# A change to a kernel

A Trainium2 kernel in Tile for eight cores. Each change is traced through the code before it is run; then its result is given, and at the end why.

## The inputs

From the reference program:

~~~python
D_MODEL = 1024
BATCH = 1
SEQ = 2048
DEPTH = 1
N_META = 16
BLOCK = 128
PAD = BLOCK - N_META
HEAD_DIM = 64
SB_HEADS = 8
SB_WIDTH = SB_HEADS * HEAD_DIM
SWA_Q_HEADS = 16
SWA_KV_HEADS = 2
SWA_GROUP = SWA_Q_HEADS // SWA_KV_HEADS
SWA_WIDTH = SWA_Q_HEADS * HEAD_DIM
SWA_KV_WIDTH = SWA_KV_HEADS * HEAD_DIM
WINDOW = 128
ROPE_THETA = 10000.0
RMS_EPS = 1e-6
SPLITS = (SB_WIDTH, SB_WIDTH, SB_WIDTH, SWA_WIDTH, SWA_KV_WIDTH, SWA_KV_WIDTH, SB_WIDTH, SWA_WIDTH, D_MODEL, D_MODEL)
IN_COLS = sum(SPLITS)
kernel_name = "hybrid_stickbreak_swa_sink_gated"
_drawn_inputs = setup_float32
def setup_float32(seed: int = 0) -> dict:
    key = jax.random.key(0)
    ks = jax.random.split(key, 10)
    f32 = jnp.float32
    x = jax.random.normal(ks[0], (BATCH, SEQ, D_MODEL), f32)
    meta_tokens = jax.random.normal(ks[1], (N_META, D_MODEL), f32)
    norm_gain = 1.0 + 0.02 * jax.random.normal(ks[2], (DEPTH, D_MODEL), f32)
    w_in = jax.random.normal(ks[3], (DEPTH, D_MODEL, IN_COLS), f32) * D_MODEL ** -0.5
    w_branch_sb = jax.random.normal(ks[4], (DEPTH, SB_WIDTH, D_MODEL), f32) * SB_WIDTH ** -0.5
    w_branch_swa = jax.random.normal(ks[5], (DEPTH, SWA_WIDTH, D_MODEL), f32) * SWA_WIDTH ** -0.5
    w_out = jax.random.normal(ks[6], (DEPTH, D_MODEL, D_MODEL), f32) * D_MODEL ** -0.5
    attn_sinks = jax.random.normal(ks[7], (DEPTH, SWA_Q_HEADS), f32)
    final_norm_gain = 1.0 + 0.02 * jax.random.normal(ks[8], (D_MODEL,), f32)
    return {"x": x, "meta_tokens": meta_tokens, "norm_gain": norm_gain, "w_in": w_in,
            "w_branch_sb": w_branch_sb, "w_branch_swa": w_branch_swa, "w_out": w_out,
            "attn_sinks": attn_sinks, "final_norm_gain": final_norm_gain}
def setup_float32(seed=0):
    import zlib
    import numpy as np
    out = dict(_drawn_inputs(seed))
    spreads = {}
    factors = {'meta_tokens': 4.942, 'norm_gain': 8.0, 'attn_sinks': 8.0, 'final_norm_gain': 3.0}
    for name, (base, spread) in spreads.items():
        noise = np.random.default_rng([zlib.crc32(name.encode()), seed]).standard_normal(out[name].shape)
        drawn = base * np.exp(spread * noise) if base else spread * noise
        out[name] = __import__('jax').numpy.asarray(drawn.astype(out[name].dtype))
    for name, factor in factors.items():
        out[name] = (out[name] * factor).astype(out[name].dtype)
    return out
def setup_inputs():
    return {k: jnp.asarray(v).astype(jnp.bfloat16) for k, v in setup_float32(0).items()}
~~~

## The kernel

This version passes the check below. Parts that the changes do not touch are left out, as marked.

~~~python
import numpy as np
import concourse.bass as bass
import concourse.tile as tile
from concourse import mybir
DT = mybir.dt
ALU = mybir.AluOpType
ACT = mybir.ActivationFunctionType
F32, BF16, F16 = DT.float32, DT.bfloat16, DT.float16
GROUPS = [list(range(8))]
NB = 16
T = 2176
PAD = 112
# ... lines 13 to 39 left out
def _plan(ops, pools, lat, pen):
# ... lines 41 to 65 left out
    held, left = {}, {n: len(o["deps"]) for n, o in ops.items()}
    ready = {n: 0.0 for n in ops if not left[n]}
    engines = sorted({a[0] for o in ops.values() for a in o["alt"]})
    at = {e: 0.0 for e in engines}
    at["X"] = 0.0
    table = None
# ... lines 72 to 74 left out
    while done < len(ops):
        while events and events[0][0] <= now + 1e-9:
            t, _, n = heapq.heappop(events)
# ... lines 78 to 87 left out
        while progress:
# ... lines 89 to 101 left out
            if best:
                _, n, e, c = best
# ... lines 104 to 107 left out
                if e == "ACT" and o["table"]:
                    table = o["table"]
# ... lines 110 to 123 left out
def kernel(tc, ins, outs):
# ... lines 125 to 139 left out
    for q in qs:
        R = 128 // q
# ... lines 142 to 144 left out
    offs = np.cumsum([0] + [p_.shape[1] for p_ in parts])
# ... lines 146 to 148 left out
    es = ExitStack()
    with es:
        cst = es.enter_context(tc.tile_pool(name="cst", bufs=1))
# ... lines 152 to 161 stand in the diff
        ew = ecm.enter_context(tc.tile_pool(name="ew", bufs=2))
        xrow = x[0].rearrange("(b r p) d -> p b r d", b=2, r=8)
        xs = [ea.tile([128, 1024], BF16, name=f"xs{i}") for i in range(3)]
        xnp = [ea.tile([128, 1024], F16, name=f"xn{i}") for i in range(3)]
        nc.sync.dma_start(out=xs[1][:], in_=xrow[:, 0, bass.ds(pid, 1), :])
        nc.sync.dma_start(out=xs[2][:], in_=xrow[:, 1, bass.ds(pid, 1), :])
# ... lines 168 to 208 left out
        def nosync(inst, prev):
            tc.add_manual_dep(inst.ins, prev.ins.name, mybir.DependencyInfo(mybir.DependencyClass.NoSync, mybir.DependencyReason.DATA), reason="issue order")
            return inst
        def later_loads(gate0):
# ... lines 213 to 226 left out
            for lo, nb in groups:
                q, R = 8 // nb, 16 * nb
                N = 1024 // q
# ... lines 230 to 234 left out
            for q in qs:
                N, R = 1024 // q, 128 // q
# ... lines 237 to 251 left out
        HI, LO = 9 * 128, 8 * 128
        Ph = [big.tile([128, HI + 1], F32, name=f"Ph{i}") for i in range(2)]
        Pl = [big.tile([128, LO + 1], F32, name=f"Pl{i}") for i in range(2)]
        wh = [big.tile([128, HI], BF16, name=f"wh{i}") for i in range(2)]
        wl = [big.tile([128, LO], BF16, name=f"wl{i}") for i in range(2)]
# ... lines 257 to 265 left out
        def prep_a(i):
            xn = xnp[i]
            ss = sm.tile([128, 1], F32, name="ss")
            nc.scalar.activation(xn[:], xs[i][:], ACT.Square, accum_out=ss[:])
            pst[i] = ss
        def prep_b(i):
# ... lines 272 to 278 stand in the diff
        hs = ExitStack()
        hc = hs.enter_context(tc.collective(replica_groups=GROUPS, shared_outs=[xg[0][:], xg[1][:], KVL[:]], sems=3))
        def head_send(i, dst, src, pat):
            inc = hc.remote_dma_broadcast_einops(dst, src, remote_sem=hc.sems[i], **pat)
            hc.wait_inc(hc.sems[i], inc, acquire=[dst])
        def send_x(g):
            head_send(g, xg[g][:], xT[1 + g][:].rearrange("p k t -> p (k t)"), dict(repeat="R p c -> S p R c"))
        def fold(eng, dst, src, lo, hi):
            for k in range(8):
                if eng is nc.scalar:
                    eng.activation(dst[:, k, lo:hi], src[:, k, lo:hi], ACT.Copy, scale=gkf[:, k:k + 1])
                else:
                    eng.tensor_scalar(dst[:, k, lo:hi], src[:, k, lo:hi], gkf[:, k:k + 1], None, ALU.mult)
# ... lines 292 to 298 stand in the diff
            nc.scalar.copy(raw[:], pk[:, :256])
            t1 = ew.tile([128, 128], F16, name="t1k")
            t2 = ew.tile([128, 128], F16, name="t2k")
            nc.vector.tensor_tensor(t1[:], raw[:, 0:128], csr[:, i, 0, :], ALU.mult)
            rsw = raw[:, 0:128].rearrange("p (g h c) -> p g h c", g=2, h=2)[:, :, ::-1, :]
# ... lines 304 to 307 left out
                nc.vector.tensor_tensor(kr[:, :, d, :], t1[:].rearrange("p (g c) -> p g c", g=2),
                                        t2[:].rearrange("p (g c) -> p g c", g=2), ALU.add)
# ... lines 310 to 316 stand in the diff
                rv = raw[:, 128 + 64 * g:192 + 64 * g]
                if i:
# ... lines 319 to 323 left out
        def kv(kb):
            if kb == 0:
                return KV0
# ... lines 327 to 333 stand in the diff
            return pa
        def proj_qk(g, c):
            c0 = 1024 * g + 512 * c
            pa = t_mm(g, c, 0)
            nc.scalar.copy(QT[0:64, c0:c0 + 512], pa[0:64, :])
            nc.vector.tensor_copy(KT[0:64, 128 + c0:640 + c0], pa[64:128, :])
        def proj_sq(g, c):
            pb = t_mm(g, c, 128)
            raw = ew.tile([128, 512], F16, name="raw")
            nc.scalar.copy(raw[:], pb[:])
            tst[g, c] = raw
        def proj_rope(g, c):
# ... lines 346 to 352 stand in the diff
            t2 = ew.tile([128, 512], F16, name="t2")
            nc.vector.tensor_tensor(t2[:], pr[:], cs[:, 1, sl], ALU.mult)
            nc.vector.tensor_tensor(SQ[0:64, 0, sl], t1[0:64, :], t2[0:64, :], ALU.add)
# ... lines 356 to 362 stand in the diff
                                     start=k == 0, stop=k == 7)
            sg = ew.tile([128, 2, 192], F32, name="sg")
            nc.scalar.activation(sg[:], pa[:, :, 64:256], ACT.Tanh, scale=0.5)
# ... lines 366 to 372 stand in the diff
                nc.tensor.matmul(pa[:, 128:192], xT[0][:, k, :], W[:, k, 256:320], start=k == 0, stop=k == 7)
            nc.vector.tensor_copy(KT[0:64, 0:128], pa[64:128, :128])
            nc.vector.tensor_copy(V[:, 0, :], pa[:, 128:192])
        NQ, RW = 512, 64
        def own_a():
            ss = sm.tile([128, 4], F32, name="ss4")
# ... lines 379 to 385 stand in the diff
            lo = groups[i][0]
# ... lines 387 to 393 stand in the diff
            nc.scalar.copy(xnT[:], pt[:, :4, :])
            own[lo] = (xo, xnT)
        def half(t, k):
            return t[:, k % 4, (k // 4) * RW:(k // 4) * RW + RW]
# ... lines 398 to 404 stand in the diff
                    nc.tensor.matmul(sc[:, 256 * h:256 * h + 256], lq, KVL[:, b % 8 - 1:b % 8 + 1, b // 8, 0:128],
                                     start=True, stop=True)
                else:
                    for s in range(2):
                        nc.tensor.matmul(sc[:, 256 * h + 128 * s:256 * h + 128 * s + 128], lq, kv(b + s)[:, 0:128],
# ... lines 410 to 417 stand in the diff
                for h in range(2):
# ... lines 419 to 431 stand in the diff
                    nc.scalar.activation(pe[:, h, :], sst[b]["smk"][:, h, :], ACT.Exp, bias=nmx[:, i, h:h + 1],
                                         accum_out=den[:, i, h:h + 1])
                sst[b]["pe"] = pe
            nc.scalar.activation(sk[:, :len(bs)], sk[:, :len(bs)], ACT.Exp)
# ... lines 436 to 449 stand in the diff
                        nc.tensor.matmul(po[:, i, 64 * h:64 * h + 64], sst[b]["pT"][:, 2 * h + s, :], kv(b + s)[:, 128:192],
                                         start=s == 0, stop=s == 1)
            sst[bs] = sst[bs] + (po,)
# ... lines 453 to 459 stand in the diff
            for i, b in enumerate(bs):
                for h in range(2):
                    c = slice(64 + 64 * h, 128 + 64 * h)
                    nc.vector.scalar_tensor_tensor(OG[:, b, c], po[:, i, 64 * h:64 * h + 64], rd[:, i, h:h + 1], SZ[:, b, c],
                                                   ALU.mult, ALU.mult)
        bst = {}
        def segs(b):
# ... lines 467 to 469 left out
            return ((nk - n_hi, nk, Ph[i_], wh[i_], HI), (0, nk - n_hi, Pl[i_], wl[i_], LO))
        def sb_z(b, i_):
            bst[b] = {"i": i_}
            nk = b + 2
            for k0, k1, P, w, ext in segs(b):
                off = ext - 128 * (k1 - k0)
                f0 = PAD if k0 == 0 else 0
# ... lines 477 to 483 stand in the diff
                        nc.tensor.matmul(z[:, hi - lo - 128:hi - lo], identb, msb, start=False, stop=True)
                    p0 = off + lo - 128 * k0
                    nc.scalar.activation(P[:, p0:p0 + hi - lo], z[:, :hi - lo], ACT.Sigmoid, scale=-0.125)
        def sb_scan(b):
            prev = None
            for k0, k1, P, w, ext in segs(b):
                off = ext - 128 * (k1 - k0)
                f0 = PAD if k0 == 0 else 0
# ... lines 492 to 495 left out
                prev = P[:, off:off + 1]
        def sb_sub(b):
            for k0, k1, P, w, ext in segs(b):
                off = ext - 128 * (k1 - k0)
                f0 = PAD if k0 == 0 else 0
                nc.gpsimd.tensor_tensor(w[:, f0:128 * (k1 - k0)], P[:, off + f0 + 1:ext + 1], P[:, off + f0:ext], ALU.subtract)
        def sb_trans(b):
            wT = wk.tile([128, 17, 128], BF16, name="wT")
            bst[b]["wT"] = wT
# ... lines 505 to 518 stand in the diff
        def bcast(dst, src, **kw):
            with tc.collective(replica_groups=GROUPS, shared_outs=[dst], sems=1) as cc:
                (recv,) = cc.sems
                inc = cc.remote_dma_broadcast_einops(dst, src, remote_sem=recv, **kw)
                cc.wait_inc(recv, inc, acquire=[dst])
# ... lines 524 to 554 left out
        head_send(2, KVL[:].rearrange("p r b c -> p r (b c)"), KVS[:].rearrange("p r b c -> p r (b c)"),
                  dict(rearrange="R p S c -> S p R c"))
        hs.close()
        nc.gpsimd.tensor_copy(sinkf[:], sink[:])
        ops = {}
# ... lines 560 to 566 stand in the diff
            return [("ACT", 0.833e-3 * n + 0.06), ("DVE", 1.05e-3 * n + 0.07)]
        T_ = {}
        C = 0.53e-3
        def copy(e, dst, src):
            if e == "ACT":
                nc.scalar.copy(dst, src)
            else:
# ... lines 574 to 580 stand in the diff
                nc.tensor.matmul(pa[:, 128:192], xT[0][:, k, :], W[:, k, 256:320], start=k == 0, stop=k == 7)
        op("meta", ("PE", 0.85), meta1, acq=[("pp", "meta")])
        def meta2(e):
            nc.vector.tensor_copy(KT[0:64, 0:128], T_["meta"][64:128, :128])
# ... lines 585 to 591 stand in the diff
        def m1(e):
            raw = T_["k0r"] = ew.tile([128, 256], F16, name="rawk")
            nc.scalar.copy(raw[:], T_["k0"][:, :256])
        op("k0r", ("ACT", 0.27), m1, ["k0"], rel=[("pp", "k0")])
        def m2(e):
            raw = T_["k0r"]
            t1 = ew.tile([128, 128], F16, name="t1k")
            t2 = ew.tile([128, 128], F16, name="t2k")
            nc.vector.tensor_tensor(t1[:], raw[:, 0:128], csr[:, 0, 0, :], ALU.mult)
            nc.vector.tensor_tensor(t2[:].rearrange("p (g h c) -> p g h c", g=2, h=2),
                                    raw[:, 0:128].rearrange("p (g h c) -> p g h c", g=2, h=2)[:, :, ::-1, :],
# ... lines 603 to 605 left out
                nc.vector.tensor_tensor(kr[:, :, d, :], t1[:].rearrange("p (g c) -> p g c", g=2),
                                        t2[:].rearrange("p (g c) -> p g c", g=2), ALU.add)
# ... lines 608 to 614 stand in the diff
        def m4(e):
            copy(e, KB[:, :, 0:128], T_["k0t"][:, 0:2, :])
            nc.sync.dma_start(out=KV0[:], in_=KB[:, bass.ds(pid // 4, 1), :])
        op("k0e", evac(256), m4, ["k0t"], rel=[("pt", "k0t")])
        op("kv0", ("X", 3.0), None, ["k0e"])
        def proj_ops(g, c, done_q, done_s):
# ... lines 621 to 633 left out
            if not done_s:
                def sq(e):
                    T_["sq", i] = t_mm(g, c, 128)
                op(f"sq{g}{c}", ("PE", 4096 * C), sq, acq=[("pp", f"sq{g}{c}")])
                def rw(e):
                    raw = tst[g, c] = ew.tile([128, 512], F16, name="raw")
                    nc.scalar.copy(raw[:], T_["sq", i][:])
                op(f"rw{g}{c}", ("ACT", 0.48), rw, [f"sq{g}{c}"], rel=[("pp", f"sq{g}{c}")], acq=[("raw", f"{g}{c}")])
# ... lines 642 to 648 stand in the diff
            def rx(e):
                t2 = T_["t2", i] = ew.tile([128, 512], F16, name="t2")
                nc.vector.tensor_tensor(t2[:], T_["rp", i][:], cs[:, 1, sl], ALU.mult)
# ... lines 652 to 654 left out
                nc.vector.tensor_tensor(SQ[64:128, 1, sl], t1[64:128, :], t2[64:128, :], ALU.add)
            op(f"S{g}{c}", ("DVE", 1.6), rx, [f"rp{g}{c}"], rel=[("pp", f"rp{g}{c}"), ("raw", f"{g}{c}")])
# ... lines 657 to 663 stand in the diff
                                         start=k == 0, stop=k == 7)
            op(f"R{b}", ("PE", 4096 * C), mm, acq=[("pp", f"R{b}")])
            def th(e):
                sg = T_["sg", b] = ew.tile([128, 2, 192], F32, name="sg")
                nc.scalar.activation(sg[:], T_["R", b][:, :, 64:256], ACT.Tanh, scale=0.5)
            op(f"sg{b}", ("ACT", 0.38), th, [f"R{b}"], acq=[("sg", b)])
            op(f"V{b}", evac32(128), lambda e: copy(e, V[:, b + 1:b + 3, :], T_["R", b][:, :, 0:64]), [f"R{b}"], rel=[("pp", f"R{b}")])
# ... lines 671 to 684 left out
        def sb_ops(b, sl_):
# ... lines 686 to 688 left out
            for s, k0, k1, ext in (("h", nk - n_hi, nk, HI), ("l", 0, nk - n_hi, LO)):
                off = ext - 128 * (k1 - k0)
                f0 = PAD if k0 == 0 else 0
                sigs = []
                for ci, c in enumerate(range(k0, k1, 4)):
                    lo = max(PAD, 128 * c)
                    hi = min(128 * (c + 4), 128 * k1)
# ... lines 696 to 702 stand in the diff
                    deps = {f"Q{b // 8}{b // 4 % 2}"}
                    for kb in range(lo // 128, (hi + 127) // 128):
                        deps.add("meta_e" if kb == 0 else f"K{(kb - 1) // 8}{(kb - 1) // 4 % 2}")
                    acq = [("z", nm)] + ([("P" + s, b)] if ci == 0 else [])
                    if ci:
                        deps.add(f"z{b}{s}0")
# ... lines 709 to 712 left out
                    def sg(e, lo=lo, hi=hi, nm=nm, p0=p0, s=s):
                        P = (Ph if s == "h" else Pl)[sl_["P" + s, b]]
# ... lines 715 to 717 left out
                def sc(e, s=s, ext=ext, off=off, f0=f0):
                    P = (Ph if s == "h" else Pl)[sl_["P" + s, b]]
                    prev = None
                    if s == "l":
                        prev = Ph[sl_["Ph", b]][:, HI - 128 * n_hi:HI - 128 * n_hi + 1]
# ... lines 723 to 726 left out
                op(f"s{b}{s}", ("DVE", 2.1e-3 * n_ + (0.13 if s == "l" else 0.06)), sc, sigs + ([f"s{b}h"] if s == "l" else []),
                   rel=[("Ph", b)] if s == "l" else [])
                def su(e, s=s, ext=ext, off=off, f0=f0, n=128 * (k1 - k0)):
                    P = (Ph if s == "h" else Pl)[sl_["P" + s, b]]
                    w = (wh if s == "h" else wl)[sl_["w" + s, b]]
                    nc.gpsimd.tensor_tensor(w[:, f0:n], P[:, off + f0 + 1:ext + 1], P[:, off + f0:ext], ALU.subtract)
                op(f"u{b}{s}", ("POOL", 2.17e-3 * n_ + 0.1), su, [f"s{b}{s}"], acq=[("w" + s, b)], rel=[("P" + s, b)])
                for c in range(k0, k1, 5):
                    n = min(5, k1 - c)
                    nm = f"t{b}{s}{c}"
# ... lines 737 to 743 stand in the diff
                    first = s == "h" and c == k0
                    op(nm, ("PE", 0.068 * n), tr, [f"u{b}{s}"] + ([] if first else [f"t{b}h{nk - n_hi}"]),
                       [("pt", nm)] + ([("wT", b)] if first else []), [("w" + s, b)])
                    op("e" + nm, evac(128 * n), lambda e, c=c, n=n, nm=nm: copy(e, T_["wT", b][:, c:c + n, :], T_[nm][:, :n, :]),
# ... lines 748 to 754 stand in the diff
            op(f"o{b}", ("DVE", 0.15), lambda e: nc.vector.scalar_tensor_tensor(
                OG[:, b, 0:64], T_["po", b][:, 0, 0:64], 0.5, SZ[:, b, 0:64], ALU.mult, ALU.mult),
               [f"pv{b}", f"SZ{b // 2 * 2}"], rel=[("po", f"b{b}")])
        def sw_ops(b):
            def sc(e):
                sst[b] = {}
                sw_scores(b)
            op(f"c{b}", ("PE", 512 * C + 0.02), sc, ["kvl", f"S{b // 8}{b // 4 % 2}"] + (["kv0"] if b == 0 else []), [("z", f"c{b}")])
# ... lines 763 to 769 stand in the diff
            def cp(e):
                sst[b]["pT"] = wk.tile([128, 4, 128], BF16, name="pT", bufs=3)
                copy(e, sst[b]["pT"][:], T_["pt", b][:, 0:4, :])
            op(f"y{b}", evac(512), cp, [f"r{b}"], [("pT", b)], [("pt", f"r{b}")])
            op(f"q{b}", ("PE", 0.2), lambda e: sw_pv((b,)), [f"y{b}"], [("po", f"s{b}")], [("pT", b)])
            op(f"w{b}", ("DVE", 0.5), lambda e: sw_out((b,)), [f"q{b}", f"SZ{b // 2 * 2}"], rel=[("po", f"s{b}")])
# ... lines 776 to 779 left out
        def oa(e):
            ss = T_["oss"] = sm.tile([128, 4], F32, name="ss4")
            for i, (lo, nb) in enumerate(groups):
                xn = ew.tile([128, NQ], F16, tag=f"xno{i % 2}", name="xno")
                nc.scalar.activation(xn[:], own[lo][:], ACT.Square, accum_out=ss[:, i:i + 1])
# ... lines 785 to 791 stand in the diff
            ms = T_["oms"] = sm.tile([128, 4], F32, name="ms")
            nc.vector.tensor_scalar(ms[:], T_["opq"][:, 0, 0:4], 1.0 / 1024, 1e-6, ALU.mult, ALU.add)
        op("oc", ("DVE", 0.07), oc, ["ob"], rel=[("po", "own")])
        def od(e):
            rs = own["rs"] = sm.tile([128, 4], F32, name="rs")
            nc.gpsimd.tensor_tensor(rs[:], T_["oms"][:], mhalf[:].to_broadcast([128, 4]), ALU.pow)
        op("od", ("POOL", 0.55), od, ["oc"])
        for i, (lo, nb) in enumerate(groups):
            def oe(e, i=i, lo=lo):
                xn = T_["oxn", i] = ew.tile([128, NQ], F16, tag=f"xno{i % 2}", name="xno")
# ... lines 802 to 808 stand in the diff
            def og(e, i=i, lo=lo):
                xnT = big.tile([128, 4, 128], F16, name=f"xnT{lo}")
                copy(e, xnT[:], T_["opt", i][:, :4, :])
                own[lo] = (own[lo], xnT)
            op(f"og{i}", evac(512), og, [f"of{i}"], rel=[("pt", f"of{i}")])
        late_open = []
        wt = {}
        def open_late(e):
            ecm.close()
            late = es.enter_context(tc.tile_pool(name="late", bufs=1, reuse_waits="tile"))
            lt2 = es.enter_context(tc.tile_pool(name="lt2", bufs=2, reuse_waits="tile"))
            late_open.extend([late, lt2])
            wt["Wg0"] = late.tile([128, 8, 1024], BF16, tag="Wg", name="Wg0")
            wt["Ws"] = late.tile([128, 8, 1024], BF16, name="Ws")
            wt["Wo"] = late.tile([128, 8, 1024], BF16, name="Wo")
            wt["Wb"] = late.tile([128, 4, 1024], BF16, name="Wb")
            for lo, nb in groups:
                own[lo] = own[lo] + (late.tile([128, 2, NQ], BF16, name=f"G{lo}"),)
            nc.sync.dma_start(out=wt["Wg0"][:], in_=wv[:, :, O_GSB:O_GSB + 1024])
            nc.sync.dma_start(out=wt["Ws"][:], in_=ins["w_branch_swa"][0].rearrange("(k p) c -> p k c", p=128))
            nc.sync.dma_start(out=wt["Wb"][:], in_=ins["w_branch_sb"][0].rearrange("(k p) c -> p k c", p=128))
# ... lines 830 to 849 stand in the diff
                                             start=k == 0, stop=k == 7)
                op(f"g{w_}{lo}", ("PE", 2.15), gm, [f"Wg{w_}", f"og{i}"], [("pp", f"g{w_}{lo}")])
                op(f"G{w_}{lo}", ("ACT", 0.48), lambda e, w_=w_, lo=lo: nc.scalar.activation(
                    own[lo][2][:, w_, :], T_["G", w_, lo][:], ACT.Tanh, scale=0.5), [f"g{w_}{lo}"], rel=[("pp", f"g{w_}{lo}")])
        ROs = {}
        def fin_ops(i, lo):
            def ex(e):
# ... lines 857 to 869 stand in the diff
                    nc.tensor.transpose(pt[:, c, :], T_["ROb", lo][:, 2 * c:2 * c + 2, :].rearrange("p a c -> p (a c)"), identb[0:RW, 0:RW])
            op(f"f0b{lo}", ("PE", 0.55), f0b, [f"f0a{lo}"], [("pt", f"f0{lo}")], [("ROb", lo)])
            def f0c(e):
                T_["ROT", lo] = late_open[0].tile([128, 12, RW], BF16, name=f"ROT{lo}")
                copy(e, T_["ROT", lo][:], T_["f0", lo][:])
# ... lines 875 to 894 stand in the diff
            def f2b(e):
                T_["MT", lo] = late_open[1].tile([128, 4, 128], BF16, name="MT")
# ... lines 897 to 903 stand in the diff
                                         start=k == 0, stop=k == 7)
            op(f"f2c{lo}", ("PE", 2.15), f2c, [f"f2b{lo}", "Wo"], [("pp", f"h{lo}")], [("MT", lo)])
            def f2d(e):
                H = T_["H", lo] = late_open[1].tile([128, NQ], F32, name="H")
                nc.vector.scalar_tensor_tensor(H[:], T_["h", lo][:], 0.5, own[lo][0][:], ALU.mult, ALU.add)
            op(f"f2d{lo}", ("DVE", 0.62), f2d, [f"f2c{lo}"], [("H", lo)], [("pp", f"h{lo}")])
            def f2e(e):
                ss = T_["ss", lo] = sm.tile([128, 1], F32, name="ss")
# ... lines 912 to 918 stand in the diff
                ms = T_["ms", lo] = sm.tile([128, 4], F32, name="ms")
                nc.vector.tensor_scalar(ms[:, :1], T_["pq", lo][:, 0, 0:1], 1.0 / 1024, 1e-6, ALU.mult, ALU.add)
            op(f"f3b{lo}", ("DVE", 0.07), f3b, [f"f3a{lo}"], rel=[("po", f"f{lo}")])
            def f3c(e):
                rs = T_["rs", lo] = sm.tile([128, 4], F32, name="rs")
                nc.gpsimd.tensor_tensor(rs[:, :1], T_["ms", lo][:, :1], mhalf[:], ALU.pow)
            op(f"f3c{lo}", ("POOL", 0.55), f3c, [f"f3b{lo}"])
            def f3d(e):
                FO = T_["FO", lo] = late_open[1].tile([128, NQ], BF16, name="FO")
                nc.vector.scalar_tensor_tensor(FO[:], T_["H", lo][:], T_["rs", lo][:, 0:1], fgq[2][:], ALU.mult, ALU.mult)
            op(f"f3d{lo}", ("DVE", 0.7), f3d, [f"f3c{lo}"], [("FO", lo)], [("H", lo)])
            def ag(e):
                ALL = T_["ALL", lo] = late_open[1].tile([128, 8, NQ], BF16, name="ALL")
                bcast(ALL[:], T_["FO", lo][:], repeat="R p c -> S p R c")
                dst = out[0, 128 * lo:128 * (lo + 4), :].rearrange("(r s) d -> r s d", s=8)
# ... lines 934 to 947 stand in the diff
~~~

## The check

Each version is built for the chip and then run in the instruction-level simulator with its race detector on. The run must end, and the outputs must be finite and agree with the reference within bounds. A version can fail by a data race, a semaphore race, a deadlock, NaN or inf, wrong values, a read of memory that it has not written, or a refusal by the build. The simulator fills memory that was never written with NaN and refuses most reads of bytes that still belong to an earlier tile. Tile gives a tile its slot at its first write; tiles of one tag take their slots in the order in which the code first writes them, while other ready work may be reordered; a deadlock over slots is found when the kernel is built.

## Change 1, to the kernel above

~~~diff
--- before.py
+++ after.py
@@ -152,10 +152,24 @@
         big = es.enter_context(tc.tile_pool(name="big", bufs=1))
         wk = es.enter_context(tc.tile_pool(name="wk", bufs=2))
         sm = es.enter_context(tc.tile_pool(name="sm", bufs=4))
-        ps_t = es.enter_context(tc.tile_pool(name="ps_t", bufs=2, space=bass.MemoryType.PSUM))
-        ps_p = es.enter_context(tc.tile_pool(name="ps_p", bufs=2, space=bass.MemoryType.PSUM))
-        ps_z = es.enter_context(tc.tile_pool(name="ps_z", bufs=2, space=bass.MemoryType.PSUM))
-        ps_o = es.enter_context(tc.tile_pool(name="ps_o", bufs=2, space=bass.MemoryType.PSUM))
+        psum = es.enter_context(tc.tile_pool(name="psum", bufs=1, space=bass.MemoryType.PSUM))
+        bank_t = [psum.tile([128, 512], F32, name=f"bank{i}") for i in range(8)]
+        banks = {"cur": None, "next": 0}
+        def pbank(shape, dt):
+            i = banks["cur"]
+            if i is None:
+                i = banks["next"]
+                banks["next"] = (i + 1) % 8
+            ap = bank_t[i][:]
+            if dt != F32:
+                ap = ap.bitcast(dt)
+            n = 1
+            for d in shape[1:]:
+                n *= d
+            ap = ap[:, :n]
+            if len(shape) == 3:
+                ap = ap.rearrange("p (a b) -> p a b", a=shape[1])
+            return ap
         es.enter_context(tc.manual_schedule(engines=order))
         ecm = ExitStack()
         ea = ecm.enter_context(tc.tile_pool(name="ea", bufs=1))
@@ -272,7 +286,7 @@
             rs = rms_tail(pst[i][:])
             nc.vector.tensor_scalar(xnp[i][:], xs[i][:], rs[:, 0:1], None, ALU.mult)
         def prep_c(i):
-            pt = ps_t.tile([128, 8, 128], F16, name="pt")
+            pt = pbank([128, 8, 128], F16)
             for k in range(8):
                 nc.tensor.transpose(pt[:, k, :], xnp[i][:, 128 * k:128 * (k + 1)], ident)
             return nc.vector.tensor_copy(xT[i][:], pt[:])
@@ -292,7 +306,7 @@
         KVS = ea.tile([128, 8, 2, 192], F16, tag="wkst", name="KVS")
         kst = {}
         def kv_a(i):
-            pk = ps_p.tile([128, 512], F32, name="pp")
+            pk = pbank([128, 512], F32)
             for k in range(8):
                 nc.tensor.matmul(pk[:, :256], xT[i][:, k, :], Wkv[:, k, :], start=k == 0, stop=k == 7)
             raw = ew.tile([128, 256], F16, name="rawk")
@@ -310,7 +324,7 @@
             kst[i] = (raw, kr)
         def kv_b(i):
             raw, kr = kst[i]
-            pt = ps_t.tile([128, 8, 128], F16, name="pt")
+            pt = pbank([128, 8, 128], F16)
             for g in range(2):
                 nc.tensor.transpose(pt[:, g, :], kr[:, g, :, :].rearrange("p d c -> p (d c)"), ident)
             for g in range(2):
@@ -327,7 +341,7 @@
             return KVL[:, (kb - 1) % 8, (kb - 1) // 8, :]
         tst = {}
         def t_mm(g, c, w0):
-            pa = ps_p.tile([128, 512], F32, name="pp")
+            pa = pbank([128, 512], F32)
             for k in range(8):
                 nc.tensor.matmul(pa[:], W[:, k, w0:w0 + 128], xg[g][:, 4 * c:4 * c + 4, 128 * k:128 * k + 128],
                                  start=k == 0, stop=k == 7)
@@ -346,7 +360,7 @@
             c0 = 1024 * g + 512 * c
             sl = slice(c0, c0 + 512)
             raw = tst[g, c]
-            pr = ps_p.tile([128, 512], F32, name="pp")
+            pr = pbank([128, 512], F32)
             nc.tensor.matmul(pr[:], perm, raw[:], start=True, stop=True)
             t1 = ew.tile([128, 512], F16, name="t1")
             nc.vector.tensor_tensor(t1[:], raw[:], cs[:, 0, sl], ALU.mult)
@@ -356,7 +370,7 @@
             nc.vector.tensor_tensor(SQ[64:128, 1, sl], t1[64:128, :], t2[64:128, :], ALU.add)
         def proj_r(g, r):
             b = 8 * g + r
-            pa = ps_p.tile([128, 2, 256], F32, name="pp")
+            pa = pbank([128, 2, 256], F32)
             for i in range(2):
                 for k in range(8):
                     nc.tensor.matmul(pa[:, i, :], xg[g][:, r + i, 128 * k:128 * k + 128], W[:, k, 256:512],
@@ -366,7 +380,7 @@
             nc.vector.tensor_copy(V[:, b + 1:b + 3, :], pa[:, :, 0:64])
             nc.vector.scalar_tensor_tensor(SZ[:, b:b + 2, :], sg[:], 1.0, pa[:, :, 64:256], ALU.add, ALU.mult)
         def proj_meta():
-            pa = ps_p.tile([128, 512], F32, name="pp")
+            pa = pbank([128, 512], F32)
             for k in range(8):
                 nc.tensor.matmul(pa[:, :128], W[:, k, 0:128], xT[0][:, k, :], start=k == 0, stop=k == 7)
             for k in range(8):
@@ -379,7 +393,7 @@
             for i, (lo, nb) in enumerate(groups):
                 xn = ew.tile([128, NQ], F16, tag=f"xno{i % 2}", name="xno")
                 nc.scalar.activation(xn[:], own[lo][:], ACT.Square, accum_out=ss[:, i:i + 1])
-            pq = ps_o.tile([128, 4, 128], F32, name="po")
+            pq = pbank([128, 4, 128], F32)
             nc.tensor.matmul(pq[:, 0, 0:4], eq[2], ss[:], start=True, stop=True)
             own["rs"] = rms_tail(pq[:, 0, 0:4], 4)
         def own_b(i):
@@ -387,7 +401,7 @@
             xo = own[lo]
             xn = ew.tile([128, NQ], F16, tag=f"xno{i % 2}", name="xno")
             nc.vector.scalar_tensor_tensor(xn[:], xo[:], own["rs"][:, i:i + 1], gbq[2][:], ALU.mult, ALU.mult)
-            pt = ps_t.tile([128, 8, 128], F16, name="pt")
+            pt = pbank([128, 8, 128], F16)
             for c in range(4):
                 nc.tensor.transpose(pt[:, c, :], xn[:, 128 * c:128 * c + 128], ident)
             xnT = big.tile([128, 4, 128], F16, name=f"xnT{lo}")
@@ -398,7 +412,7 @@
         sst = {}
         def sw_scores(b):
             st = sst[b] = {}
-            sc = ps_z.tile([128, 512], F32, name="z")
+            sc = pbank([128, 512], F32)
             for h in range(2):
                 lq = SQ[:, h, 128 * b:128 * b + 128]
                 if b % 8:
@@ -410,8 +424,8 @@
                                          start=True, stop=True)
             st["sc"] = sc
         def sw_max(bs):
-            mx = sm.tile([128, 2, 2], F32, name="mx")
-            sk = sm.tile([128, 2, 2], F32, name="sk")
+            mx = sm.tile([128, 2, 2], F32, name="mx", bufs=16)
+            sk = sm.tile([128, 2, 2], F32, name="sk", bufs=16)
             for i, b in enumerate(bs):
                 smk = wk.tile([128, 2, 256], F32, name="smk")
                 mask = msw if b else msw0
@@ -419,13 +433,13 @@
                     nc.vector.tensor_tensor_reduce(smk[:, h, :], sst[b]["sc"][:, 256 * h:256 * h + 256], mask, 0.125,
                                                    sinkf[:, h:h + 1], ALU.add, ALU.max, mx[:, i, h:h + 1])
                 sst[b]["smk"] = smk
-            nmx = sm.tile([128, 2, 2], F32, name="nmx")
+            nmx = sm.tile([128, 2, 2], F32, name="nmx", bufs=16)
             nc.vector.tensor_scalar(nmx[:, :len(bs)], mx[:, :len(bs)], -1.0, None, ALU.mult)
             nc.vector.tensor_tensor(sk[:, :len(bs)], nmx[:, :len(bs)], sinkf[:].unsqueeze(1).to_broadcast([128, len(bs), 2]), ALU.add)
             sst[bs] = (nmx, sk)
         def sw_exp(bs):
             nmx, sk = sst[bs]
-            den = sm.tile([128, 2, 2], F32, name="den")
+            den = sm.tile([128, 2, 2], F32, name="den", bufs=16)
             for i, b in enumerate(bs):
                 pe = wk.tile([128, 2, 256], BF16, name="pe", bufs=3)
                 for h in range(2):
@@ -436,14 +450,14 @@
             sst[bs] = (den, sk)
         def sw_trans(b):
             st = sst[b]
-            pt = ps_t.tile([128, 8, 128], BF16, name="pt")
+            pt = pbank([128, 8, 128], BF16)
             for q in range(4):
                 nc.tensor.transpose(pt[:, q, :], st["pe"][:, q // 2, 128 * (q % 2):128 * (q % 2) + 128], identb)
             pT = wk.tile([128, 4, 128], BF16, name="pT", bufs=3)
             nc.vector.tensor_copy(pT[:], pt[:, 0:4, :])
             st["pT"] = pT
         def sw_pv(bs):
-            po = ps_o.tile([128, 4, 128], F32, name="po")
+            po = pbank([128, 4, 128], F32)
             for i, b in enumerate(bs):
                 for h in range(2):
                     for s in range(2):
@@ -453,7 +467,7 @@
         def sw_out(bs):
             den, sk, po = sst[bs]
             n_ = len(bs)
-            rd = sm.tile([128, 2, 2], F32, name="rd")
+            rd = sm.tile([128, 2, 2], F32, name="rd", bufs=16)
             nc.vector.tensor_tensor(rd[:, :n_], den[:, :n_], sk[:, :n_], ALU.add)
             nc.vector.tensor_scalar(rd[:, :n_], rd[:, :n_], 2.0, None, ALU.mult)
             nc.vector.reciprocal(rd[:, :n_], rd[:, :n_])
@@ -477,7 +491,7 @@
                 for c in range(k0, k1, 4):
                     lo = max(PAD, 128 * c)
                     hi = min(128 * (c + 4), 128 * k1)
-                    z = ps_z.tile([128, 512], F32, name="z")
+                    z = pbank([128, 512], F32)
                     last = hi == 128 * nk
                     nc.tensor.matmul(z[:, :hi - lo], QT[:, 128 * b:128 * b + 128], KT[:, lo:hi], start=True, stop=not last)
                     if last:
@@ -505,14 +519,14 @@
             for k0, k1, P, w, ext in segs(b):
                 for c in range(k0, k1, 5):
                     n = min(5, k1 - c)
-                    pt = ps_t.tile([128, 8, 128], BF16, name="pt")
+                    pt = pbank([128, 8, 128], BF16)
                     for q in range(n):
                         nc.tensor.transpose(pt[:, q, :], w[:, 128 * (c - k0 + q):128 * (c - k0 + q + 1)], identb)
                     nc.scalar.copy(wT[:, c:c + n, :], pt[:, :n, :])
         def sb_out(b):
             nk = b + 2
             wT = bst[b]["wT"]
-            po = ps_o.tile([128, 4, 128], F32, name="po")
+            po = pbank([128, 4, 128], F32)
             for q in reversed(range(nk)):
                 nc.tensor.matmul(po[:, 0, 0:64], wT[:, q, :], V[:, q, :], start=q == nk - 1, stop=q == 0)
             nc.vector.scalar_tensor_tensor(OG[:, b, 0:64], po[:, 0, 0:64], 0.5, SZ[:, b, 0:64], ALU.mult, ALU.mult)
@@ -560,7 +574,10 @@
         def op(name, alt, fn, deps=(), acq=(), rel=(), table=None, prio=0.0):
             if isinstance(alt[0], str):
                 alt = [alt]
-            ops[name] = dict(alt=alt, fn=fn, deps=list(deps), acq=list(acq), rel=list(rel), table=table, prio=prio)
+            kind = {"pp": "zp", "z": "zp"}
+            acq = [a for k in acq for a in ([(kind.get(k[0], k[0]), k[1]), ("ps", k[1])] if k[0] in ("pp", "pt", "z", "po") else [k])]
+            rel = [a for k in rel for a in ([(kind.get(k[0], k[0]), k[1]), ("ps", k[1])] if k[0] in ("pp", "pt", "z", "po") else [k])]
+            ops[name] = dict(alt=alt, fn=fn, deps=list(deps), acq=acq, rel=rel, table=table, prio=prio)
         def evac(n):
             return [("ACT", 0.833e-3 * n + 0.06), ("DVE", 0.52e-3 * n + 0.08)]
         def evac32(n):
@@ -574,7 +591,7 @@
                 nc.vector.tensor_copy(dst, src)
         op("kvl", ("X", 6.0), None)
         def meta1(e):
-            pa = T_["meta"] = ps_p.tile([128, 512], F32, name="pp")
+            pa = T_["meta"] = pbank([128, 512], F32)
             for k in range(8):
                 nc.tensor.matmul(pa[:, :128], W[:, k, 0:128], xT[0][:, k, :], start=k == 0, stop=k == 7)
             for k in range(8):
@@ -585,7 +602,7 @@
             nc.vector.tensor_copy(V[:, 0, :], T_["meta"][:, 128:192])
         op("meta_e", ("DVE", 0.35), meta2, ["meta"], rel=[("pp", "meta")])
         def m0(e):
-            pk = T_["k0"] = ps_p.tile([128, 512], F32, name="pp")
+            pk = T_["k0"] = pbank([128, 512], F32)
             for k in range(8):
                 nc.tensor.matmul(pk[:, :256], xT[0][:, k, :], Wkv[:, k, :], start=k == 0, stop=k == 7)
         op("k0", ("PE", 1.1), m0, acq=[("pp", "k0")])
@@ -608,7 +625,7 @@
             nc.vector.tensor_copy(KB[:, :, 128:192], raw[:, 128:256].rearrange("p (g c) -> p g c", g=2))
         op("k0x", ("DVE", 0.65), m2, ["k0r"])
         def m3(e):
-            pt = T_["k0t"] = ps_t.tile([128, 8, 128], F16, name="pt")
+            pt = T_["k0t"] = pbank([128, 8, 128], F16)
             for g in range(2):
                 nc.tensor.transpose(pt[:, g, :], T_["k0k"][:, g, :, :].rearrange("p d c -> p (d c)"), ident)
         op("k0t", ("PE", 0.14), m3, ["k0x"], acq=[("pt", "k0t")])
@@ -642,7 +659,7 @@
             else:
                 op(f"rw{g}{c}", ("X", 0.0), None, acq=[("raw", f"{g}{c}")])
             def rp(e):
-                T_["rp", i] = ps_p.tile([128, 512], F32, name="pp")
+                T_["rp", i] = pbank([128, 512], F32)
                 nc.tensor.matmul(T_["rp", i][:], perm, tst[g, c][:], start=True, stop=True)
             op(f"rp{g}{c}", ("PE", 0.28), rp, [f"rw{g}{c}"], acq=[("pp", f"rp{g}{c}")])
             sl = slice(c0, c0 + 512)
@@ -657,7 +674,7 @@
         def projr_ops(g, r):
             b = 8 * g + r
             def mm(e):
-                pa = T_["R", b] = ps_p.tile([128, 2, 256], F32, name="pp")
+                pa = T_["R", b] = pbank([128, 2, 256], F32)
                 for i in range(2):
                     for k in range(8):
                         nc.tensor.matmul(pa[:, i, :], xg[g][:, r + i, 128 * k:128 * k + 128], W[:, k, 256:512],
@@ -696,7 +713,7 @@
                     last = hi == 128 * nk
                     nm = f"z{b}{s}{ci}"
                     def mm(e, lo=lo, hi=hi, last=last, nm=nm):
-                        z = T_[nm] = ps_z.tile([128, 512], F32, name="z")
+                        z = T_[nm] = pbank([128, 512], F32)
                         nc.tensor.matmul(z[:, :hi - lo], QT[:, 128 * b:128 * b + 128], KT[:, lo:hi], start=True, stop=not last)
                         if last:
                             nc.tensor.matmul(z[:, hi - lo - 128:hi - lo], identb, msb, start=False, stop=True)
@@ -737,7 +754,7 @@
                     def tr(e, s=s, c=c, n=n, k0=k0, nm=nm):
                         if ("wT", b) not in T_:
                             T_["wT", b] = wk.tile([128, 17, 128], BF16, name="wT")
-                        pt = T_[nm] = ps_t.tile([128, 8, 128], BF16, name="pt")
+                        pt = T_[nm] = pbank([128, 8, 128], BF16)
                         w = (wh if s == "h" else wl)[sl_["w" + s, b]]
                         for q in range(n):
                             nc.tensor.transpose(pt[:, q, :], w[:, 128 * (c - k0 + q):128 * (c - k0 + q + 1)], identb)
@@ -748,7 +765,7 @@
                        [nm], rel=[("pt", nm)])
                     tl.append("e" + nm)
             def pv(e):
-                po = T_["po", b] = ps_o.tile([128, 4, 128], F32, name="po")
+                po = T_["po", b] = pbank([128, 4, 128], F32)
                 for q in reversed(range(nk)):
                     nc.tensor.matmul(po[:, 0, 0:64], T_["wT", b][:, q, :], V[:, q, :], start=q == nk - 1, stop=q == 0)
             op(f"pv{b}", ("PE", 0.045 * nk), pv, tl + ["meta_e"] + [f"V{i}" for i in range(0, b + 1, 2)], [("po", f"b{b}")], [("wT", b)])
@@ -763,7 +780,7 @@
             op(f"x{b}", ("DVE", 1.0), lambda e: sw_max((b,)), [f"c{b}"], [("smk", b)], [("z", f"c{b}")])
             op(f"p{b}", ("ACT", 1.2), lambda e: sw_exp((b,)), [f"x{b}"], [("pe", b)], [("smk", b)], table="exp")
             def tr(e):
-                pt = T_["pt", b] = ps_t.tile([128, 8, 128], BF16, name="pt")
+                pt = T_["pt", b] = pbank([128, 8, 128], BF16)
                 for q in range(4):
                     nc.tensor.transpose(pt[:, q, :], sst[b]["pe"][:, q // 2, 128 * (q % 2):128 * (q % 2) + 128], identb)
             op(f"r{b}", ("PE", 0.27), tr, [f"p{b}"], [("pt", f"r{b}")], [("pe", b)])
@@ -785,7 +802,7 @@
         op("xo", ("X", 8.0), None)
         op("oa", ("ACT", 2.5), oa, ["xo"], [("xno", "oa0"), ("xno", "oa1")], [("xno", "oa0"), ("xno", "oa1")])
         def ob(e):
-            pq = T_["opq"] = ps_o.tile([128, 4, 128], F32, name="po")
+            pq = T_["opq"] = pbank([128, 4, 128], F32)
             nc.tensor.matmul(pq[:, 0, 0:4], eq[2], T_["oss"][:], start=True, stop=True)
         op("ob", ("PE", 0.25), ob, ["oa"], [("po", "own")])
         def oc(e):
@@ -802,7 +819,7 @@
                 nc.vector.scalar_tensor_tensor(xn[:], own[lo][:], own["rs"][:, i:i + 1], gbq[2][:], ALU.mult, ALU.mult)
             op(f"oe{i}", ("DVE", 0.7), oe, ["od"], [("xno", f"oe{i}")])
             def of(e, i=i):
-                pt = T_["opt", i] = ps_t.tile([128, 8, 128], F16, name="pt")
+                pt = T_["opt", i] = pbank([128, 8, 128], F16)
                 for c in range(4):
                     nc.tensor.transpose(pt[:, c, :], T_["oxn", i][:, 128 * c:128 * c + 128], ident)
             op(f"of{i}", ("PE", 0.27), of, [f"oe{i}"], [("pt", f"of{i}")], [("xno", f"oe{i}")])
@@ -830,20 +847,22 @@
             nc.sync.dma_start(out=wt["Wo"][:], in_=ins["w_out"][0].rearrange("(k p) c -> p k c", p=128))
         last_early = ["k0e", "S00", "S01", "S10", "S11"] + [f"SZ{b}" for b in range(0, 16, 2)] + [f"V{b}" for b in range(0, 16, 2)] + [f"og{i}" for i in range(4)]
         op("late", ("X", 0.0), open_late, last_early)
-        op("Wg0", ("X", 8.5), None, ["late"])
-        op("Ws", ("X", 14.5), None, ["late"])
-        op("Wb", ("X", 17.5), None, ["late"])
-        op("Wo", ("X", 23.5), None, ["late"])
+        prev = "late"
+        for nm, c in (("Wg0", 6.0), ("Ws", 6.0), ("Wb", 3.0), ("Wo", 6.0)):
+            op(nm + "d", ("DMA", c), None, [prev])
+            op(nm, ("X", 2.0), None, [nm + "d"])
+            prev = nm + "d"
         def load_g1(e):
             wt["Wg1"] = late_open[0].tile([128, 8, 1024], BF16, tag="Wg", name="Wg1")
             nc.sync.dma_start(out=wt["Wg1"][:], in_=wv[:, :, O_GSW:O_GSW + 1024])
         op("lg1", ("X", 0.0), load_g1, [f"G0{lo}" for lo, _ in groups])
-        op("Wg1", ("X", 8.5), None, ["lg1"])
+        op("Wg1d", ("DMA", 6.0), None, ["lg1"])
+        op("Wg1", ("X", 2.5), None, ["Wg1d"])
         for w_ in range(2):
             for i, (lo, nb) in enumerate(groups):
                 def gm(e, w_=w_, lo=lo):
                     xo, xnT, G = own[lo]
-                    pg = T_["G", w_, lo] = ps_p.tile([128, 512], F32, name="pp")
+                    pg = T_["G", w_, lo] = pbank([128, 512], F32)
                     for k in range(8):
                         for jq in range(2):
                             nc.tensor.matmul(pg[jq * RW:jq * RW + RW, :], half(xnT, k), wt[f"Wg{w_}"][:, k, NQ * jq:NQ * jq + NQ],
@@ -857,13 +876,14 @@
                 ROs[lo] = RO = (late_open[0] if late_open and i > 1 else big).tile([RW, 8, 192], BF16, name=f"RO{lo}")
                 bcast(RO[:], OG[:, lo:lo + 4, :], rearrange="R (a S) b c -> S (b a) R c")
             op(f"X{lo}", ("POOL", 0.8), ex, [f"o{b}" for b in range(lo, lo + 4)] + [f"w{b}" for b in range(lo, lo + 4)] + (["late"] if i > 1 else []))
-            op(f"A{lo}", ("X", 4.0), None, [f"X{lo}"] + (["late"] if i <= 1 else []))
+            op(f"Ad{lo}", ("DMA", 0.7), None, [f"X{lo}"] + (["late"] if i <= 1 else []))
+            op(f"A{lo}", ("X", 2.0), None, [f"Ad{lo}"])
             def f0a(e):
                 ROb = T_["ROb", lo] = late_open[1].tile([RW, 8, 64], BF16, name="ROb")
                 nc.vector.tensor_copy(ROb[:], ROs[lo][:, :, 0:64])
             op(f"f0a{lo}", ("DVE", 0.22), f0a, [f"A{lo}"], [("ROb", lo)])
             def f0b(e):
-                pt = T_["f0", lo] = ps_t.tile([128, 12, RW], BF16, tag="pt", name="pt")
+                pt = T_["f0", lo] = pbank([128, 12, RW], BF16)
                 for c in range(8):
                     nc.tensor.transpose(pt[:, 4 + c, :], ROs[lo][:, c, 64:192], identb[0:RW, 0:RW])
                 for c in range(4):
@@ -875,20 +895,20 @@
             op(f"f0c{lo}", evac(768), f0c, [f"f0b{lo}"], rel=[("pt", f"f0{lo}")])
             for nm, Wn, k0, nk, gi in (("M2", "Ws", 4, 8, 1), ("M", "Wb", 0, 4, 0)):
                 def ym(e, nm=nm, Wn=Wn, k0=k0, nk=nk):
-                    py = T_["y", nm, lo] = ps_p.tile([128, 512], F32, name="pp")
+                    py = T_["y", nm, lo] = pbank([128, 512], F32)
                     for k in range(nk):
                         for jq in range(2):
                             nc.tensor.matmul(py[jq * RW:jq * RW + RW, :], T_["ROT", lo][:, k0 + k, :], wt[Wn][:, k, jq * NQ:jq * NQ + NQ],
                                              start=k == 0, stop=k == nk - 1)
                 op(f"y{nm}{lo}", ("PE", 0.27 * nk), ym, [f"f0c{lo}", Wn], [("pp", f"y{nm}{lo}")])
                 def ys(e, nm=nm, gi=gi):
-                    dst = T_[nm, lo] = late_open[1].tile([128, NQ], BF16, name=nm)
+                    dst = T_[nm, lo] = late_open[0].tile([128, NQ], BF16, name=f"{nm}_{lo}")
                     nc.vector.scalar_tensor_tensor(dst[:], own[lo][2][:, gi, :], 1.0, T_["y", nm, lo][:], ALU.add, ALU.mult)
                 op(f"v{nm}{lo}", ("DVE", 0.62), ys, [f"y{nm}{lo}", f"G{gi}{lo}"], [(nm, lo)], [("pp", f"y{nm}{lo}")])
             op(f"va{lo}", ("DVE", 0.35), lambda e: nc.vector.tensor_tensor(T_["M", lo][:], T_["M", lo][:], T_["M2", lo][:], ALU.add),
                [f"vM{lo}", f"vM2{lo}"])
             def f2a(e):
-                pt = T_["f2", lo] = ps_t.tile([128, 8, 128], BF16, name="pt")
+                pt = T_["f2", lo] = pbank([128, 8, 128], BF16)
                 for c in range(4):
                     nc.tensor.transpose(pt[:, c, :], T_["M", lo][:, 128 * c:128 * c + 128], identb)
             op(f"f2a{lo}", ("PE", 0.27), f2a, [f"va{lo}"], [("pt", f"f2{lo}")], [("M", lo)])
@@ -897,7 +917,7 @@
                 copy(e, T_["MT", lo][:], T_["f2", lo][:, :4, :])
             op(f"f2b{lo}", evac(512), f2b, [f"f2a{lo}"], [("MT", lo)], [("pt", f"f2{lo}")])
             def f2c(e):
-                py = T_["h", lo] = ps_p.tile([128, 512], F32, name="pp")
+                py = T_["h", lo] = pbank([128, 512], F32)
                 for k in range(8):
                     for jq in range(2):
                         nc.tensor.matmul(py[jq * RW:jq * RW + RW, :], half(T_["MT", lo], k), wt["Wo"][:, k, jq * NQ:jq * NQ + NQ],
@@ -912,7 +932,7 @@
                 nc.scalar.activation(T_["M2", lo][:], T_["H", lo][:], ACT.Square, accum_out=ss[:])
             op(f"f2e{lo}", ("ACT", 0.62), f2e, [f"f2d{lo}"], rel=[("M2", lo)])
             def f3a(e):
-                pq = T_["pq", lo] = ps_o.tile([128, 4, 128], F32, name="po")
+                pq = T_["pq", lo] = pbank([128, 4, 128], F32)
                 nc.tensor.matmul(pq[:, 0, 0:1], eq[2], T_["ss", lo][:], start=True, stop=True)
             op(f"f3a{lo}", ("PE", 0.3), f3a, [f"f2e{lo}"], [("po", f"f{lo}")])
             def f3b(e):
@@ -934,14 +954,17 @@
                 for jq in range(2):
                     nc.sync.dma_start(out=dst[:, :, jq * NQ:jq * NQ + NQ], in_=ALL[jq * RW:jq * RW + RW, :, :])
             op(f"ag{lo}", ("POOL", 0.8), ag, [f"f3d{lo}"], [("ALL", lo)])
-            op(f"agx{lo}", ("X", 5.0), None, [f"ag{lo}"], rel=[("FO", lo)])
-            op(f"out{lo}", ("X", 6.0), None, [f"agx{lo}"], rel=[("ALL", lo)])
+            op(f"agd{lo}", ("DMA", 3.0), None, [f"ag{lo}"])
+            op(f"agx{lo}", ("X", 1.8), None, [f"agd{lo}"], rel=[("FO", lo)])
+            op(f"outd{lo}", ("DMA", 3.3), None, [f"agx{lo}"])
+            op(f"out{lo}", ("X", 2.0), None, [f"outd{lo}"], rel=[("ALL", lo)])
         for i, (lo, nb) in enumerate(groups):
             fin_ops(i, lo)
-        pools = dict(pp=2, pt=2, z=2, po=2, Ph=2, Pl=2, wh=2, wl=2, wT=2, smk=2, pe=3, pT=3, raw=2, sg=2, xno=2,
-                     M=2, M2=2, MT=2, H=2, FO=2, ALL=2, ROb=2)
-        order_, held, _ = _plan(ops, pools, 0.2, 10.0)
+        pools = dict(ps=8, zp=5, pt=2, po=2, Ph=2, Pl=2, wh=2, wl=2, wT=2, smk=2, pe=3, pT=3, raw=2, sg=2, xno=2,
+                     M=4, M2=4, MT=2, H=2, FO=2, ALL=2, ROb=2)
+        order_, held, _ = _plan(ops, pools, 0.2, 3.0)
         slot_of.update(held)
         for _, n, e, _ in order_:
             if ops[n]["fn"]:
+                banks["cur"] = next((held[k] for k in ops[n]["acq"] if k[0] == "ps"), None)
                 ops[n]["fn"](e)
~~~

### Trace

1. The diff in order, without judgement:
   - Four two-buffer PSUM pools become one `psum` pool with `bank0`..`bank7`, plus `pbank`, which returns a view of one bank.
   - `prep_c`, `kv_a`, `kv_b`, `t_mm`, `proj_*`, `own_*`, `sw_*` and `sb_*` take views from `pbank`.
   - `mx`, `sk`, `nmx`, `den` and `rd` get `bufs=16`.
   - `op` maps `pp` and `z` to `zp`, and adds a `("ps", name)` key to each `pp`, `pt`, `z` or `po` acquire and release.
   - Planned ops take `pbank` views.
   - The weight waits, `A{lo}`, `agx{lo}` and `out{lo}` split into a `DMA` op and an `X` op.
   - `M` and `M2` move from `late_open[1]` to `late_open[0]`, with a name per `lo`.
   - The pools become `ps=8, zp=5, pt=2, po=2, M=4, M2=4`, the penalty becomes 3.0, and `banks["cur"]` is set before each op.

2. PSUM space. Each `bank{i}` is 512 fp32, which is 2048 bytes or one bank. Eight names with `bufs=1` take 8 × 2 KiB = 16 KiB, exactly the PSUM per partition that the Trainium skill's PSUM page gives. The old pools are gone, so nothing else takes a bank.

3. View shapes. `[128, 8, 128]` F16 needs 1024 elements, and the bitcast of 512 fp32 gives 1024. `[128, 12, RW]` BF16 needs 12 × 64 = 768 of 1024. `[128, 2, 256]` and `[128, 4, 128]` F32 need 512. A two-dimensional shape skips the rearrange and stays `[128, 512]`. Each view starts at byte 0 of its bank, so a matmul output stays within one bank. The transposes keep 2-byte outputs in even unit-step runs of 128 or 64. No view is out of bounds.

4. Do the old waits for a free PSUM slot disappear with the pools? A bank tile is never released, so reuse is now an ordinary write after read on one tile. Dependencies are tracked from the access history, and two engines in one bank are serialised. For `k0`, the matmul writes bank i and `m1` reads it on ScalarE. A later op that gets i is emitted afterwards, so its first matmul waits for that read. The semaphores come from recorded accesses, so a race between two engines here needs an untracked access, and the views all derive from `bank_t[i][:]`.

5. Emission order now carries correctness: if a new writer of bank i is emitted before an old reader, that reader gets new contents. Is each bank held until its last reader is emitted?
   - `meta`, released by `meta_e`: the reads are in `meta2`.
   - `k0` by `k0r`; `k0t` by `k0e`.
   - `rp{g}{c}` by `S{g}{c}`, whose first vector line reads it.
   - `c{b}` by `x{b}`, `r{b}` by `y{b}`, and `s{b}` by `w{b}`.
   - `b{b}` by `o{b}`, `own` by `oc`, and `f{lo}` by `f3b{lo}`.
   - `yM..` by `vM..`, and `h{lo}` by `f2d{lo}`.

   These close on the printed lines.

6. `R{b}` has more readers: `th` on ScalarE, the `V{b}` copy, and the gate product made in `SZ{b}`. `V{b}` lists a release, and the `SZ{b}` op is left out. Can `V{b}` alone free the bank? The planner must allow several releasers of one key: `("Ph", b)` is released by `s{b}l` as well as by `u{b}h`, and the low scan needs the high half's `prev`. A count of releasers fits that, and the new `ps` key copies each release. Whether `SZ{b}` also releases is in left-out lines, so no failure follows from what is printed.

7. Do two acquisitions share a `ps` name now that the pool prefix is dropped?
   - `f0{lo}` gives f00, f04, f08, f012; `f2{lo}` gives f20, f24, f28, f212; the `po` name `f{lo}` gives f0, f4, f8, f12. They are distinct.
   - `yM{lo}` gives yM0, yM4, yM8, yM12; `yM2{lo}` gives yM20, yM24, yM28, yM212. They are distinct.
   - `s{b}`, `sq{g}{c}`, `r{b}` and `R{b}` differ by letter or case.
   - `g0..`, `g1..`, `z{b}{s}{ci}`, `t{b}{s}{c}`, `c{b}` and `b{b}` meet nothing.

   No key is held twice.

8. Bank selection. Before the plan `cur` is None, and round robin hands out 0, 1, 2 and so on. A long-held view would be overtaken after eight calls, but `prep_c`, `kv_a` and `kv_b` evacuate their view in the same function. In the plan, `next(held[k] ...)` yields a slot in 0..7, the same kind of index that `Ph[sl_[...]]` uses. Each printed op calling `pbank` calls it once and acquires once: `sw_pv((b,))` under `("po", "s{b}")`, `sw_scores(b)` under `("z", "c{b}")`. Slot 0 is not mistaken for None, because the test is `i is None`.

9. Can the planner stall over banks? The caps are 5 + 2 + 2 = 9 against eight banks, so all pools cannot be full together. With both `po` held for gates that wait on `SZ`, six banks remain, up to five of them for `R{b}` and the other `zp` ops. A score or projection bank is freed by evacuation; a held P or wT resource may still need score, projection, `pt` or `po` banks to proceed. No cycle appears in the printed dependencies.

10. Slots of tagged tiles. `mx`, `sk`, `nmx`, `den` and `rd` are made once per b, 16 times, so sixteen buffers mean no reuse. `M_{lo}` and `M2_{lo}` are unique, matching M=4. `vM2` writes M2, `va` reads it, and `f2e` overwrites it before its release. `smk`, `pe`, `pT`, `wT`, `H`, `FO`, `ALL` and `ROb` keep caps equal to their bufs.

11. SBUF growth. M and M2 go from 2 × 2 × 1 KiB to 8 × 1 KiB, which is +4 KiB. Five small tags gain 12 buffers each at 32 bytes: 1920 bytes. The growth is about 5.9 KiB. The total cannot be formed because the `cst`, W and xg allocations are left out. The visible late stage is large (weights 56 KiB, ALL 16 KiB, P and w arrays about 26 KiB), so space is a residual risk.

12. Timing ops. `Wg0d`, `Ad{lo}` and `outd{lo}` have no function, so they only move the plan. The chain late, `Wg0d`, `Wsd`, `Wbd`, `Wod` is acyclic. Real loads are still ordered by tile tracking. `"DMA"` joins `engines` through `o["alt"]`. `A{lo}` reaches `late` through `Ad{lo}`, so `late_open[1]` exists for `f0a`.

13. Weighing. No certain fault was found. The riskiest new access is the `SZ{b}` read of the shared bank after `V{b}`; it is covered only if the gate op is among the counted releasers, as the double release of `("Ph", b)` suggests. Next are SBUF space and a slot-order deadlock under the new plan. The forecast is a pass.

Verdict before the run: it passes the check (chance of passing: 72 in 100).

### Result

The version passed the check.

## Why change 1 passed

A near version deadlocked:

~~~text
concourse.bass_interp.DeadlockException: Deadlock detected!
Tile sk_964 (needed by I-970, InstTensorTensor from kernel.py::438) is waiting for a slot of tag 'sk' (without tag= or offset=, a tile's tag is its name) of pool 'sm' (bufs=4); all of that tag's slots are held by sk_780, sk_795, sk_842, sk_901.
Tile Wg1_1094 (needed by I-1095, InstDMACopy from kernel.py::857) is waiting for a slot of tag 'Wg' of pool 'late' (bufs=1); all of that tag's slots are held by Wg0_719.
If the tiles on a line above must be live at the same time, raise bufs= for their tag or give some of them another tag.
[cut]
~~~

From that version to this one:

~~~diff
--- before.py
+++ after.py
@@ -425,6 +425,6 @@
             st["sc"] = sc
         def sw_max(bs):
-            mx = sm.tile([128, 2, 2], F32, name="mx")
-            sk = sm.tile([128, 2, 2], F32, name="sk")
+            mx = sm.tile([128, 2, 2], F32, name="mx", bufs=16)
+            sk = sm.tile([128, 2, 2], F32, name="sk", bufs=16)
             for i, b in enumerate(bs):
                 smk = wk.tile([128, 2, 256], F32, name="smk")
@@ -434,5 +434,5 @@
                                                    sinkf[:, h:h + 1], ALU.add, ALU.max, mx[:, i, h:h + 1])
                 sst[b]["smk"] = smk
-            nmx = sm.tile([128, 2, 2], F32, name="nmx")
+            nmx = sm.tile([128, 2, 2], F32, name="nmx", bufs=16)
             nc.vector.tensor_scalar(nmx[:, :len(bs)], mx[:, :len(bs)], -1.0, None, ALU.mult)
             nc.vector.tensor_tensor(sk[:, :len(bs)], nmx[:, :len(bs)], sinkf[:].unsqueeze(1).to_broadcast([128, len(bs), 2]), ALU.add)
@@ -440,5 +440,5 @@
         def sw_exp(bs):
             nmx, sk = sst[bs]
-            den = sm.tile([128, 2, 2], F32, name="den")
+            den = sm.tile([128, 2, 2], F32, name="den", bufs=16)
             for i, b in enumerate(bs):
                 pe = wk.tile([128, 2, 256], BF16, name="pe", bufs=3)
@@ -468,5 +468,5 @@
             den, sk, po = sst[bs]
             n_ = len(bs)
-            rd = sm.tile([128, 2, 2], F32, name="rd")
+            rd = sm.tile([128, 2, 2], F32, name="rd", bufs=16)
             nc.vector.tensor_tensor(rd[:, :n_], den[:, :n_], sk[:, :n_], ALU.add)
             nc.vector.tensor_scalar(rd[:, :n_], rd[:, :n_], 2.0, None, ALU.mult)
~~~

The easiest place to break is the life of `sk`. `sw_max` writes it in op `x{b}`, `sw_exp` rewrites it, and its last read is in `sw_out`, op `w{b}`, which also needs `SZ{b // 2 * 2}`. No planner pool counts it. The counted stages between `x{b}` and `w{b}` are smk 2, pe 3, pt 2, pT 3 and po 2, so the caps alone admit up to 12 live blocks, against four slots in the near version.

Its message says that `sk_964` waits while `sk_780`, `sk_795`, `sk_842` and `sk_901` hold all four slots of tag `sk` of pool `sm`. Both `x{b}` and `w{b}` are DVE ops, and `tc.manual_schedule` is given the engines. Likely the fifth `x` was placed before the `w` that would free a slot, so neither could proceed. The `Wg1` line is likely a consequence: `Wg0` is freed only by gate ops stuck behind this.

`bufs=16` on `sk` closes it: `sw_max` runs once for each of 16 blocks, so no slot is reused. `den`, live from `p{b}` to `w{b}`, has the same gap (up to 10 by the caps) and the same cure.

The kernel before the change also had four slots. Its plan, with pt, po, pp and z at 2 each and penalty 10.0, likely kept at most four live. The deciding rule comes from the message and the code.

On a chip. No chip run of this version is shown, and a pass in the simulator leaves that open.

The trace in hindsight. The forecast was right. Step 10 decided it: "sixteen buffers mean no reuse" matches 16 calls of `sw_max` and removes the wait that the near version met. That step did not say why four were too few: `sk` has no planner key and lives until `w{b}`. The recounts agree: 16 KiB of PSUM, caps summing to 9, 1920 bytes for the small tags, and about 5.9 KiB of growth. Steps 6, 9 and 11 rested partly on left-out lines: the counted releasers, the planner's body and the SBUF total. The pass settles for the checker the doubts on space, slot order and the `SZ{b}` read of a shared bank. It does not show how the planner counts releasers.

To carry over. When a change loosens a planner that fixes engine order, list each tile that crosses several ops but has no planner key, and compare its `bufs` with the number of blocks that the counted stages allow between its first write and last read.
